# A change to a kernel

A Trainium2 kernel in Tile. Each change is traced through the code before it is run; then its result is given, and at the end why.

## The inputs

From the reference program:

~~~python
D_MODEL = 1024
BATCH = 1
SEQ = 256
DEPTH = 1
FOURIER_GROUPS = 4
FOURIER_GROUP_DIM = 128
D_FOURIER = FOURIER_GROUPS * FOURIER_GROUP_DIM
D_CONV = D_MODEL
CONV_WIDTH = 3
N_BRANCHES = 2
D_IN_PROJ = D_FOURIER + 3 * D_CONV + N_BRANCHES * D_MODEL
N_EXPERTS = 16
EC_CAPACITY = 2
D_EXPERT = 2048
N_MOD = 6
RMS_EPS = 1e-6
PLE_DIM = 256
EPS = 1e-6
LRU_WIDTH = 1024
LRU_BLOCKS = 8
LRU_BLOCK = LRU_WIDTH // LRU_BLOCKS
LRU_CONV = 4
LRU_C = 8.0
N_HEADS = 8
HEAD_DIM = 128
N_KV_HEADS = 2
GROUP = N_HEADS // N_KV_HEADS
ATTN_WIDTH = N_HEADS * HEAD_DIM
KV_WIDTH = N_KV_HEADS * HEAD_DIM
IDX_HEADS = 8
IDX_DIM = 64
TOPK_MAX = 256
Q_BLOCK = 128
N_BUCKETS = 32
MAX_DISTANCE = 128
D_FF = 3072
FFN_CONV = 3
IN_SPLITS = (LRU_WIDTH, LRU_WIDTH, ATTN_WIDTH, KV_WIDTH, KV_WIDTH,
             IDX_HEADS * IDX_DIM, IDX_DIM, IDX_HEADS, D_MODEL, D_MODEL)
IN_WIDTH = sum(IN_SPLITS)
DEPTH_3 = 2
N_MIXERS = 3
HEAD_DIM_3 = 64
N_HEADS_3 = D_MODEL // HEAD_DIM_3
D_FF_3 = 2816
def setup_inputs(seed=0):
    out = dict(first_inputs(seed))
    for name, value in second_inputs(seed + 1).items():
        if name != "x":
            out[name + "_2"] = value
    for name, value in third_inputs(seed + 2).items():
        if name != "x":
            out[name + "_3"] = value
    return out
def setup_inputs(seed=0):
    import zlib
    import numpy as np
    out = dict(_drawn_inputs(seed))
    spreads = {}
    factors = {'g_norm_mix': 3.415,
     'b_gate': 7.129,
     'g_norm_moe': 4.852,
     'b_router': 8.0,
     'lru_conv_b_2': 3.728,
     'lru_ba_2': 8.0,
     'lru_bx_2': 8.0,
     'q_norm_2': 7.429,
     'k_norm_2': 7.9,
     'ffn_conv_b_2': 8.0,
     'ple_norm_2': 6.779,
     'ffn1_norm_3': 8.0,
     'mix_norm_3': 8.0,
     'ffn2_norm_3': 8.0,
     'nsa_ck_pe_3': 8.0,
     'swa_sinks_3': 166.33,
     'final_norm_3': 186.408,
     'nsa_cv_pe_3': 8.0}
    for name, (base, spread) in spreads.items():
        noise = np.random.default_rng([zlib.crc32(name.encode()), seed]).standard_normal(out[name].shape)
        drawn = base * np.exp(spread * noise) if base else spread * noise
        out[name] = jnp.asarray(drawn.astype(out[name].dtype))
    for name, factor in factors.items():
        out[name] = (out[name] * factor).astype(out[name].dtype)
    return out
~~~

## The kernel

This version passes the check below. Parts that the changes do not touch are left out, as marked.

~~~python
from contextlib import ExitStack
import numpy as np
import concourse.bass as bass
import concourse.tile as tile
from concourse import mybir
F32 = mybir.dt.float32
F32R = mybir.dt.float32r
AF = mybir.ActivationFunctionType
OP = mybir.AluOpType
AX = mybir.AxisListType
PSUM = bass.MemoryType.PSUM
P = 128
D = 1024
S = 256
# ... lines 15 to 28 left out
    pos, tile_i, at = {}, 0, 0
# ... lines 30 to 41 left out
    for name, (t, at, m) in pos.items():
        rows[t, at:at + m] = given[name].reshape(m, P)
    return rows
def host_constants():
# ... lines 46 to 66 left out
    diag = np.where(k <= q, 0.0, 1.0)
# ... lines 68 to 81 left out
class Stream:
    def __init__(self, kn, slots, wb, cap=4096):
        self.kn, self.cap, self.slots, self.wb = kn, cap, slots, wb
        self.units, self.chunks = [], []
        self.extra, self.extra_n = None, 0
        self.out_perm = self.out_extra = self.out_dense = self.busy = 0
        self.next_dma = self.next_prep = self.next_use = 0
        self.open = None
        self.phase = self.stop = None
        self.owed = []
    def slot(self, name, dt):
        return self.kn.slotp.tile([P, self.cap], dt, name=name, tag="slot", bufs=self.kn.SLOTS)
# ... lines 94 to 138 left out
        at = [i * nk // parts for i in range(parts + 1)]
# ... lines 140 to 157 left out
        kn = self.kn
# ... lines 159 to 191 left out
        kn = self.kn
# ... lines 193 to 242 left out
class Kern:
    SLOTS = 6
    WB = 3
    def __init__(self, ctx, tc, A, out, stages=(1, 2, 3)):
        self.tc, self.nc, self.A, self.out, self.stages = tc, tc.nc, A, out, stages
        nc = self.nc
        self.V, self.SC, self.G, self.T = nc.vector, nc.scalar, nc.gpsimd, nc.tensor
        self.slotp = ctx.enter_context(tc.tile_pool(name="slots", bufs=1))
        self.fx = ctx.enter_context(tc.tile_pool(name="fixed", bufs=1))
        self.ps = ctx.enter_context(tc.tile_pool(name="ps", bufs=1, space=PSUM))
        self.dram = ctx.enter_context(tc.tile_pool(name="scratch", bufs=1, space=bass.MemoryType.DRAM))
        ctx.enter_context(tc.manual_schedule())
        self.st = Stream(self, self.SLOTS, self.WB)
        self.late, self.tails = [], []
        self.fine = False
        self.clock = 0
        self.bgs = []
        self.norm = None
    def pool(self, name, side="left"):
        return self.tc.tile_pool(name=name, bufs=1, side=side, reuse_waits="tile")
# ... lines 263 to 266 left out
        return self.ps.tile([P, 512], F32, name=name, tag="A", bufs=8)
    psB = psA
    def mm(self, out, lhsT, rhs, start, stop):
        self.nc.tensor.matmul(out, lhsT, rhs, start=start, stop=stop, skip_group_check=True)
    def col(self, name, i):
        t, at, n = self.pos[name]
        assert i < n
        return self.PT[:, t * P + at + i:t * P + at + i + 1]
    def cols(self, name, i0=0, n=None):
        t, at, m = self.pos[name]
        n = m - i0 if n is None else n
        return self.PT[:, t * P + at + i0:t * P + at + i0 + n]
    def split(self, hi, lo, src, scale=None):
        if scale is None:
            self.SC.activation(hi, src, AF.Copy)
            self.V.tensor_tensor(lo, src, hi, op=OP.subtract)
        else:
            self.SC.activation(hi, src, AF.Copy, scale=scale)
            self.V.scalar_tensor_tensor(lo, src, scale, hi, op0=OP.mult, op1=OP.subtract)
# ... lines 286 to 290 left out
    def lin_fm(self, w, x, ps, start=True, stop=True, fs=(0, 1), cut=None):
        wh, wl = w
        xh, xl = x
        nk = wh.shape[1]
        whole = cut is None and stop
        for k0, k1 in self.cuts(nk, cut):
            for f in fs:
                o = ps[:, f * 256:(f + 1) * 256]
                c = slice(f * P, (f + 1) * P)
                if self.fine and cut is None and f == 1 and nk == 8:
                    self.tick()
                for k in range(k0, k1):
                    self.mm(o, wh[:, k, c], xh[:, k, :], start and k == 0 and (f == fs[0] or whole), False)
                    self.mm(o, wh[:, k, c], xl[:, k, :], False, False)
                    self.mm(o, wl[:, k, c], xh[:, k, :], False, stop and k == nk - 1)
    def lin_tm(self, w, x, ps, cut=None):
# ... lines 307 to 309 left out
        for k0, k1 in self.cuts(nk, cut):
            for t in range(2):
# ... lines 312 to 315 left out
                for k in range(k0, k1):
                    self.mm(o, xh[:, k, c], wh[:, k, :], k == 0 and (t == 0 or cut is None), False)
                    self.mm(o, xh[:, k, c], wl[:, k, :], False, False)
                    self.mm(o, xl[:, k, c], wh[:, k, :], False, k == nk - 1)
    def after(self, f):
        self.late.append(f)
    def advance(self, n):
        todo, rest = self.late[:n], self.late[n:]
        keep = []
        self.late = []
        for f in todo:
            g = f if hasattr(f, "__next__") else f()
            if hasattr(g, "__next__"):
                try:
                    (self.tails if next(g) else keep).append(g)
                except StopIteration:
                    pass
        self.late = keep + rest + self.late
    def tick(self):
        self.clock += 1
        self.advance(len(self.late))
        for g in self.tails:
            next(g)
        self.late, self.tails = self.tails + self.late, []
# ... lines 340 to 342 left out
    def step(self, products, evac=None, now=False):
        if self.fine:
            products()
            if self.norm is not None:
                self.norm.pe_step()
            if now:
                for _ in evac():
                    pass
                evac = None
            self.tick()
            if evac is not None:
                g = evac()
                if g is not None:
                    next(g, None)
                    self.late.append(g)
            return
        n = len(self.late)
        self.clock += 2
        products()
        if self.norm is not None:
            self.st.settle()
            self.norm.pe_step()
        self.advance(n)
        if now:
            evac()
        elif evac is not None:
            self.late.append(evac)
        self.st.settle()
        for g in self.tails:
            next(g)
        self.late, self.tails = self.tails + self.late, []
        self.background()
# ... lines 375 to 380 left out
    def flush(self):
        while self.late or self.tails:
            self.late, self.tails = self.tails + self.late, []
            self.advance(len(self.late))
    def drain(self, g):
        while g in self.bgs:
            n = len(self.late)
            try:
                next(g)
            except StopIteration:
# ... lines 391 to 403 stand in the diff
        else:
            for f in range(2):
                kn.SC.activation(sq[:, f * 256:(f + 1) * 256], x2[:, f * 256:(f + 1) * 256], AF.Square, scale=self.gain(2 * self.n + f))
        if self.n == 3 and self.late:
            self.last = sq
        elif self.n:
            kn.G.tensor_tensor(self.acc, self.acc, sq, op=OP.add)
        self.n += 1
# ... lines 412 to 417 stand in the diff
                c = (i % 2) * 256 + t * P
                kn.mm(ps[:, t:t + 1], (self.acc, self.last)[i // 2][:, c:c + P], kn.ones[:, 0:1], i == 0, i == n - 1)
        return ps[:, 0:2]
    def root(self, m, n=D):
        kn = self.kn
        ms = kn.fx.tile([P, 2], F32, name="ms", tag="ms", bufs=2)
        kn.V.tensor_scalar(ms, m, 1.0 / n, EPS, op0=OP.mult, op1=OP.add)
        rc = kn.fx.tile([P, 2], F32, name="rc", tag="rc", bufs=4)
        kn.G.tensor_tensor(rc, ms, kn.nhalf[:, 0:2], op=OP.pow)
        return rc
    def columns(self):
        self.rc = self.root(self.mean())
    def rows(self, rc=None):
        kn = self.kn
        rc = self.rc if rc is None else rc
        ps = kn.psB("rps")
        for t in range(2):
            kn.mm(ps[:, t * P:(t + 1) * P], rc[:, t:t + 1].to_broadcast([P, P]), kn.ident, True, True)
        rb = kn.fx.tile([P, 256], F32, name="rb", tag="rb", bufs=2)
        kn.SC.activation(rb, ps[:, 0:256], AF.Copy)
        self.rb = rb
        return rb
# ... lines 440 to 445 stand in the diff
        self.state += 1
    @property
# ... lines 448 to 453 stand in the diff
        self.first.kn = kn
        self.state = self.n = 0
        self.owed = []
        self.ps = kn.psB("nps")
    def pair(self, x2):
        kn = self.kn
        sq = kn.fx.tile([P, 512], F32, name="nacc", tag="nacc", bufs=2)
        kn.SC.activation(sq, x2, AF.Square)
        self.owed.append((self.n, sq))
        self.n += 1
        if self.n < 3:
            self.add()
    def add(self):
        j, sq = self.owed.pop(0)
        for f in range(2):
            k = 2 * j + f
            for t in range(2):
                c = f * 256 + t * P
                self.kn.mm(self.ps[:, 2 * t:2 * t + 2], sq[:, c:c + P], self.sums[:, k, :], k == 0 and t == 0, k == 7)
    def columns(self):
        kn = self.kn
# ... lines 475 to 477 left out
        r1 = self.first.rc = self.root(m[:, 0])
        m2 = kn.fx.tile([P, 2], F32, name="m2", tag="ms", bufs=2)
        kn.V.tensor_tensor(m2, m[:, 1], r1, op=OP.mult)
        kn.V.tensor_tensor(m2, m2, r1, op=OP.mult)
        r2 = self.root(m2)
        self.rc = kn.fx.tile([P, 2], F32, name="r12", tag="rc", bufs=4)
        kn.V.tensor_tensor(self.rc, r1, r2, op=OP.mult)
    def rows(self, rc=None):
        kn = self.kn
        super().rows()
        rb = self.first.rows()
        def scale():
            for h in range(4):
                yield
                for k in (2 * h, 2 * h + 1):
                    kn.V.scalar_tensor_tensor(kn.xT[:, k, :], kn.xT[:, k, :], self.g1(k), rb, op0=OP.mult, op1=OP.mult)
        kn.bgs.append(scale())
class Next:
    def __init__(self, kn, gain, norm=None, at=None):
        self.kn, self.gain = kn, gain
        self.hi, self.lo = (kn.act("xgh"), kn.act("xgl")) if at is None else (at[:, 0], at[:, 1])
        self.norm = norm or Norm(kn)
    def pair(self, j):
        kn = self.kn
# ... lines 502 to 507 stand in the diff
def load_rows(kn, pool, t0, t1, q):
    rows = pool.tile([P, t1 - t0, P], F32, name=f"rows{t0}")
    n = kn.used[t0] if t1 == t0 + 1 else P
    q.dma_start(rows[:n], kn.A["rows"][t0:t1, :n, :].rearrange("t r p -> r t p"))
    for t in range(t0, t1):
        kn.rows[t] = rows[:, t - t0, :]
def setup(kn, pool):
    nc, A = kn.nc, kn.A
    kn.pos, n = row_layout()
    fx = kn.fx
    kn.used = [0] * n
    for t, at, m in kn.pos.values():
        kn.used[t] = at + m
    kn.rows = {}
    kn.xin = kn.bigp.tile([P, 2, D], F32, name="xin", tag="big")
# ... lines 523 to 526 left out
    kn.ident = fx.tile([P, P], F32, name="ident")
    nc.scalar.dma_start(kn.ident, A["const_ident"])
    kn.ones = fx.tile([P, 4], F32, name="ones")
    nc.vector.memset(kn.ones, 1.0)
    kn.nhalf = fx.tile([P, 8], F32, name="nhalf")
    nc.gpsimd.memset(kn.nhalf, -0.5)
    kn.PT = fx.tile([P, (n - 1) * P + kn.used[-1]], F32, name="PT")
    kn.identr = fx.tile([P, P], F32R, name="identr")
    kn.xT = fx.tile([P, 8, S], F32, name="xT")
def params(kn, t):
    ps = kn.psB("pt")
    n = kn.used[t]
    kn.T.transpose(ps[:, :n], kn.rows[t][:n, :], kn.ident[:n, :n])
    kn.V.tensor_copy(kn.PT[:, t * P:t * P + n], ps[:, :n])
def turn_x(kn):
    for j in range(4):
        ps = kn.psB("xps")
        for f in range(2):
            for t in range(2):
                kn.T.transpose(ps[:, f * 256 + t * P:f * 256 + (t + 1) * P], kn.xin[:, t, (2 * j + f) * P:(2 * j + f + 1) * P], kn.ident)
        kn.V.tensor_copy(kn.xT[:, 2 * j:2 * j + 2, :].rearrange("p a b -> p (a b)"), ps)
def flat(ap):
    return ap.rearrange("p a b -> p (a b)")
# ... lines 550 to 585 left out
def plan_experts(kn):
    st, A = kn.st, kn.A
    kn.ue = {}
    for e in range(16):
        for nm in ("w_gate_e", "w_up_e"):
            W = A[nm][0, e].rearrange("(c p i) n -> c p (i n)", p=P, i=2)
            for c in range(4):
                kn.ue[e, nm, c] = st.rows(2, 2, 2048, W[c])
        W = A["w_down_e"][0, e].rearrange("(c p i) n -> c p (i n)", p=P, i=4)
# ... lines 595 to 598 left out
class Blocks:
    def __init__(self, tiles):
        self.tiles = tiles
# ... lines 602 to 604 left out
def block_one(kn, outer):
    nc, A, st, V, SC, G = kn.nc, kn.A, kn.st, kn.V, kn.SC, kn.G
    modp = outer.enter_context(kn.pool("mods"))
    with ExitStack() as ctx:
# ... lines 609 to 612 left out
        def act(name, dt=F32R):
            return pool.tile([P, 8, S], dt, name=name, tag="act", bufs=6)
        def half_act(name):
            return pool.tile([P, 2, 2, S], F32R, name=name, tag="half", bufs=2)
# ... lines 617 to 623 left out
        def ada(c):
# ... lines 625 to 631 left out
            part = pool.tile([P, 512], F32, name="part", tag="part", bufs=2)
# ... lines 633 to 645 left out
        rc = nrm.root(ms)
# ... lines 647 to 678 left out
        def u_unit(j):
            ps = kn.psA()
            w = st.take(kn.u1["u", j])
            def evac():
# ... lines 683 to 759 left out
        for j in range(8):
            ps = kn.psA()
            w = st.take(kn.u1["g", j])
            def evac(ps=ps, j=j):
# ... lines 764 to 772 left out
        for j in range(4):
# ... lines 774 to 777 left out
            def half(pa=pa, ga=ga):
                V.tensor_tensor(flat(ga), pa, flat(ga), op=OP.mult)
            def evac(pb=None, j=j, ga=ga, gb=gb):
# ... lines 781 to 795 left out
    for j in range(4):
        ps = kn.psA()
        w = st.take(kn.u1["wo", j])
        def evac(ps=ps, j=j):
# ... lines 800 to 810 left out
class Route:
    def __init__(self, kn, outer, nrm, par):
        V = kn.V
        self.kn, self.nrm = kn, nrm
        self.ohp = outer.enter_context(kn.pool("ohp")).tile([P, 2, 512], F32, name="ohp")
        self.ctx = ExitStack()
        rp = self.pool = self.ctx.enter_context(kn.pool("route"))
        self.wa, br, self.iot = par
        self.af = af = rp.tile([P, 8], F32, name="af")
        V.tensor_scalar(af, kn.mod[:, 32:40], 1.0, None, op0=OP.add)
        V.tensor_tensor(af, af, kn.cols("g_norm_moe"), op=OP.mult)
        self.brow = rp.tile([P, 16], F32, name="brow")
        self.ab = rp.tile([P, 2, 8], F32, name="ab")
        ab0 = rp.tile([P, 16], F32, name="ab0")
        V.tensor_copy(ab0[:, 0:8], af)
        V.tensor_copy(ab0[:, 8:16], kn.mod[:, 24:32])
        self.pts = []
        self.lq = None
        def rows():
            ps = kn.psB("brps")
            for k in range(8):
                kn.mm(ps[0:16, 0:1], self.wa[:, k, :], kn.mod[:, 24 + k:25 + k], k == 0, k == 7)
            V.tensor_tensor(self.wa, self.wa, af[:, :, None].to_broadcast([P, 8, 16]), op=OP.mult)
            V.tensor_tensor(br, br, ps[0:16, 0:1], op=OP.add)
            yield
            ps = kn.psB("brps")
            kn.mm(ps[:, 0:16], br.to_broadcast([16, P]), kn.ident[0:16, 0:16], True, True)
            V.tensor_copy(self.brow, ps[:, 0:16])
        def order():
            ps = kn.psB("abT")
            kn.T.transpose(ps[0:16, 0:P], ab0, kn.ident)
            r16 = rp.tile([16, P], F32, name="r16")
            V.tensor_copy(r16, ps[0:16, 0:P])
            yield
            ps = kn.psB("abp")
            for f in range(2):
                for i in range(2):
                    kn.mm(ps[64 * f:64 * f + 64, 16 * i:16 * i + 16], r16.rearrange("r (m i) -> r i m", i=2)[:, i, :], kn.ident[0:16, 0:16], True, True)
            for f in range(2):
                o = slice(64 * f, 64 * f + 64)
                for n in range(2):
                    V.tensor_copy(self.ab[o, n, :].rearrange("p (c i) -> p c i", i=2),
                                  ps[o, 0:32].rearrange("p (i n c f) -> p n f c i", i=2, n=2, f=2)[:, n, f])
        kn.after(rows)
        kn.after(order)
    def pair(self, j):
        kn = self.kn
        if j == 0:
            self.lq = kn.psB("lq")
        if j == 3:
            self.nrm.columns()
        ps = kn.psA("htp")
        at = [(k, t) for k in (2 * j, 2 * j + 1) for t in range(2)]
        for k, t in at:
            kn.mm(self.lq[:, t * 16:(t + 1) * 16], kn.xT[:, k, t * P:(t + 1) * P], self.wa[:, k, :], k == 0 and t == 0, k == 7)
        for k, t in at:
            kn.T.transpose(ps[:, t * 256 + (k % 2) * P:t * 256 + (k % 2 + 1) * P], kn.xT[:, k, t * P:(t + 1) * P], kn.ident)
        self.pts.append(ps)
def experts(kn, route, outer, more):
    nc, A, st, V, SC, G = kn.nc, kn.A, kn.st, kn.V, kn.SC, kn.G
    mod, xT = kn.mod, kn.xT
    with ExitStack() as ctx:
        ohp = route.ohp
        with route.ctx:
            rp = route.pool
            rc = route.nrm.rc
# ... lines 877 to 948 left out
        acc = [kn.psA("moeacc") for _ in range(4)]
# ... lines 950 to 962 left out
        follow = kn.follow = None
        for e in range(16):
# ... lines 965 to 985 left out
            for c in range(4):
                ch = kn.ue[e, "w_down_e", c]
                w = st.view(ch)
                for h in range(2):
                    for i in range(4):
                        kn.mm(py[h][32 * i:32 * i + 32, :], hT[:, i, 32 * c:32 * c + 32], w[:, i, h * 512:(h + 1) * 512], c == 0, c == 3)
                st.free(ch)
            y = pool.tile([P, D], F32, name="y", tag="y", bufs=2)
            SC.activation(y[:, 0:512], py[0], AF.Copy)
# ... lines 995 to 998 left out
        if more:
            follow = kn.follow = Next(kn, lambda k: g12[:, k:k + 1], TwoNorms(kn, lambda k: kn.col("g_final", k), sums), xg)
        for j in range(4):
            for f in range(2):
                k = 2 * j + f
                V.scalar_tensor_tensor(xT[:, k, :], acc[j][:, f * 256:(f + 1) * 256], mod[:, 40 + k:41 + k], xT[:, k, :], op0=OP.mult, op1=OP.add)
            if follow is not None:
                follow.pair(j)
# ... lines 1007 to 1028 left out
def ffn(kn, plan, nx, gated, add, nxt, lend=0):
    st, sizes = kn.st, plan["sizes"]
    last = len(sizes) - 1
    hs, acc, cur = {}, None, {}
    follow = None
    for it in plan["order"]:
        if it[0] in ("gate", "up"):
# ... lines 1036 to 1039 left out
            if it[0] == "gate":
                cur["g"] = ps
                kn.step(lambda: kn.lin_fm(w, nx.x, ps, cut=(2, 4, 6) if p == 0 else None))
            else:
                if q == 0:
                    hs[g] = (kn.act("hh"), kn.act("hl")) if g != 1 else (kn.act2("hh"), kn.act2("hl"))
                def evac(p=p, q=q, g=g, pg=cur["g"], pu=ps):
                    o = slice(2 * q, 2 * q + 2)
                    t = yield from gated(p, pg, pu)
                    yield
                    kn.SC.activation(hs[g][0][:, o, :], t, AF.Copy)
                    kn.V.tensor_tensor(hs[g][1][:, o, :], t, hs[g][0][:, o, :], op=OP.subtract)
                kn.step(lambda: kn.lin_fm(w, nx.x, ps), evac)
        else:
            _, g, j, u = it
            if g == last - 1 and j == 0:
                st.slots -= lend
            if acc is None:
                acc = [kn.psA("acc") for _ in range(4)]
            if g == last and j == 0:
                kn.flush()
                follow = nxt()
            w = st.take(u)
            n = sizes[g]
            x = (hs[g][0][:, :n], hs[g][1][:, :n])
# ... lines 1065 to 1071 stand in the diff
    st = kn.st
    u = kn.u2 = {}
    W = kn.A["w_in_2"][0]
    kw = lambda a, b: W[:, a:b].rearrange("(k p) n -> p k n", p=P)
    o_ki = 4096
    u["ki"] = st.unit(3, 8, 256, [((0, P), (0, 64), kw(o_ki, o_ki + 64)), ((0, P), (64, 256), kw(o_ki, o_ki + 192))])
# ... lines 1078 to 1080 left out
def plan_two(kn):
# ... lines 1082 to 1086 left out
    W = A["w_in_2"][0]
    o_q, o_k, o_v, o_qi, o_ga, o_gb = 2048, 3072, 3328, 3584, 4168, 5192
    col = dict(q=(W, o_q), lx=(W, 0), lg=(W, 1024), ga=(W, o_ga), gb=(W, o_gb), qi=(W, o_qi), k=(W, o_k), v=(W, o_v), lb=(A["w_lru_br_2"][0], 0))
    def add(key):
        w, c = col[key[0] if isinstance(key, tuple) else key]
        u[key] = st.linear(ph, w, 0, 8, c + 256 * (key[1] if isinstance(key, tuple) else 0))
# ... lines 1093 to 1107 left out
    kn.ffn2 = plan_ffn(st, ph, A["w_up_2"][0], 3072, A["w_down_2"][0])
# ... lines 1109 to 1111 left out
def prepare_two(kn, pool):
    nc, A, V, SC = kn.nc, kn.A, kn.V, kn.SC
    fx = kn.fx
# ... lines 1115 to 1124 left out
    ps = kn.psB("t5")
    kn.mm(ps[0:8, 0:384], rbt, oh, True, True)
# ... lines 1127 to 1130 left out
    kn.t5 = scr
    sp = kn.sp4 = fx.tile([P, 8], F32, name="sp4")
# ... lines 1133 to 1135 left out
    SC.activation(t[0], t[0], AF.Sigmoid, scale=-1.0)
    V.tensor_scalar(t[1], t[0], -1.0, 2.0, op0=OP.mult, op1=OP.add)
    V.reciprocal(t[1], t[1])
    V.tensor_tensor(t[0], t[0], t[1], op=OP.mult)
    V.tensor_tensor(t[1], t[0], t[0], op=OP.mult)
    V.tensor_scalar(t[2], t[1], 1.0 / 17, 1.0 / 15, op0=OP.mult, op1=OP.add)
    for n in (13, 11, 9, 7, 5, 3, 1):
        V.tensor_tensor(t[2], t[2], t[1], op=OP.mult)
        V.tensor_scalar(t[2], t[2], 1.0 / n, None, op0=OP.add)
    V.tensor_tensor(t[2], t[2], t[0], op=OP.mult)
    V.tensor_scalar(t[3], lam, -1.0, 0.0, op0=OP.mult, op1=OP.max)
    V.scalar_tensor_tensor(sp, t[2], 2.0, t[3], op0=OP.mult, op1=OP.add)
    V.tensor_scalar(sp, sp, 4.0, None, op0=OP.mult)
def mixer_two(kn, nx):
    nc, A, st, V, SC, G = kn.nc, kn.A, kn.st, kn.V, kn.SC, kn.G
    u = kn.u2
    xT, act = kn.xT, kn.act
    with ExitStack() as ctx:
        pool = ctx.enter_context(kn.pool("two"))
        def ring(name, tag, bufs, dt=F32):
# ... lines 1156 to 1160 left out
        norm = nx.norm
        kn.norm = norm
        p3 = lambda ps: ps.rearrange("p (a b) -> p a b", a=2)
        def unit(key, products, evac=None, x=None, **kw):
# ... lines 1165 to 1213 left out
        def recurrence():
            for q in range(4):
# ... lines 1216 to 1219 left out
                pss = []
# ... lines 1221 to 1288 left out
        def bias_rows(g):
            W = h4("W4")
            nc.gpsimd.dma_start(W, bass.AP(tensor=kn.t5.tensor, offset=kn.t5.offset + 4 * g * P * 384 + 127, ap=[[383, P], [P * 384, 4], [1, S]]))
            return W
        def index():
            todo = [(t, hp) for t in range(2) for hp in range(4)]
            pend = []
            while todo or pend:
                now = []
# ... lines 1298 to 1321 left out
        def part(g, t):
# ... lines 1323 to 1329 left out
            pss = []
# ... lines 1331 to 1388 left out
        unit("ki", kn.lin_fm, ki_evac, cut=4)
        for j in range(2):
            unit(("qi", j), kn.lin_fm, qi_evac(j))
        V.tensor_tensor(rc2, norm.rc, norm.rc, op=OP.mult)
        att = attention()
        kn.bgs.append(att)
        unit(("lx", 0), kn.lin_fm, lx_evac(0))
        unit("k", kn.lin_tm, head_norm(flat(kT), kn.col("k_norm_2", 0)))
# ... lines 1397 to 1400 left out
        def sig_evac(dst, j):
            def run(ps):
                m = dst[:, 2 * j:2 * j + 2, :]
                V.tensor_tensor(m, p3(ps), norm.rb2, op=OP.mult)
                yield
                SC.activation(flat(m), flat(m), AF.Sigmoid)
            return run
        def q_unit(j):
            unit(("q", j), kn.lin_tm, head_norm(flat(qT[:, 2 * j:2 * j + 2, :]), kn.col("q_norm_2", 0)))
        for key in u["middle"]:
            n, j = key if isinstance(key, tuple) else (key, 0)
            if n == "lx":
                unit(key, kn.lin_fm, lx_evac(j))
            elif n == "q":
                q_unit(j)
            elif n == "v":
                unit(key, kn.lin_tm, v_evac)
            else:
                unit(key, kn.lin_fm, sig_evac(m1, j))
        yh, yl = act("yh"), act("yl")
        for j in range(4):
            def lg_evac(ps, j=j):
                o = slice(2 * j, 2 * j + 2)
# ... lines 1424 to 1426 left out
                V.tensor_tensor(p3(t), p3(ps), norm.rb2, op=OP.mult)
# ... lines 1428 to 1431 left out
                G.tensor_tensor(t, t, flat(ua[:, o, :]), op=OP.mult)
                SC.activation(yh[:, o, :], p3(t), AF.Copy)
                yield
                V.tensor_tensor(yl[:, o, :], p3(t), yh[:, o, :], op=OP.subtract)
            unit(("lg", j), kn.lin_fm, lg_evac)
        gb = None
        for key in u["later"]:
            n, j = key
            if n == "lb":
                if j == 0:
                    kn.flush()
                def lb_evac(ps, j=j):
                    m = flat(m1[:, 2 * j:2 * j + 2, :])
                    V.tensor_tensor(m, ps, m, op=OP.mult)
                unit(key, kn.lin_fm, lb_evac, x=(yh, yl))
            else:
                if gb is None:
                    gb = act("gb", F32)
                unit(key, kn.lin_fm, sig_evac(gb, j))
# ... lines 1451 to 1454 left out
        for j in range(4):
            def evac(ps, j=j):
                o = slice(2 * j, 2 * j + 2)
                t = ring("mt", "k2", 4)
                V.tensor_tensor(t, ps, flat(gb[:, o, :]), op=OP.mult)
                V.tensor_tensor(t, t, flat(m1[:, o, :]), op=OP.add)
                kn.split(mh[:, o, :], ml[:, o, :], p3(t))
# ... lines 1462 to 1468 stand in the diff
    for j, un in enumerate(units):
        w = kn.st.take(un)
        ps = kn.psA()
        def evac(ps=ps, j=j):
            o = flat(kn.xT[:, 2 * j:2 * j + 2, :])
            kn.V.tensor_tensor(o, ps, o, op=OP.add)
            follow.pair(j)
        kn.step(lambda: kn.lin_fm(w, x, ps, cut=6 if j == 0 else None), evac)
    kn.flush()
def ffn_two(kn, nx):
    V, SC, G = kn.V, kn.SC, kn.G
    with ExitStack() as ctx:
        kn.open_act2(ctx)
        pool = ctx.enter_context(kn.pool("ffn2"))
        kn.norm = nx.norm
        p3 = lambda ps: ps.rearrange("p (a b) -> p a b", a=2)
        def gated(p, pg, pu):
            rb2 = nx.norm.rb2
# ... lines 1487 to 1492 left out
            for f in range(2):
                SC.activation(t[:, f, :], g[:, f, 2:258], AF.Copy, scale=kn.col("ffn_conv_w_2", 48 + 2 * p + f))
            yield
            for f in range(2):
                k = 2 * p + f
                for i in (1, 0):
                    V.scalar_tensor_tensor(t[:, f, :], g[:, f, i:i + 256], kn.col("ffn_conv_w_2", 24 * i + k), t[:, f, :], op0=OP.mult, op1=OP.add)
                SC.activation(t[:, f, :], t[:, f, :], AF.Gelu_apprx_tanh, bias=kn.col("ffn_conv_b_2", k))
# ... lines 1501 to 1509 stand in the diff
    pin = pool.tile([P, 2, 256], F32, name="pin")
    nc.gpsimd.dma_start(pin, A["p_2"][0, 0].rearrange("(t p) n -> p t n", p=P))
    kn.pT = [pool.tile([P, 2, S], F32R, name=f"pT{i}") for i in range(2)]
    def run():
        for _ in range(4):
            yield
        ps = kn.psB("pT")
        for f in range(2):
            for t in range(2):
                kn.T.transpose(ps[:, f * 256 + t * P:f * 256 + (t + 1) * P], pin[:, t, f * P:(f + 1) * P], kn.ident)
        yield
        kn.split(*kn.pT, ps.rearrange("p (a b) -> p a b", a=2))
    kn.bgs.append(run())
def ple_two(kn, nx, nxt):
    nc, A, st, V, SC, G = kn.nc, kn.A, kn.st, kn.V, kn.SC, kn.G
    u = kn.u2
    with ExitStack() as ctx:
        pool = ctx.enter_context(kn.pool("ple"))
        p3 = lambda ps: ps.rearrange("p (a b) -> p a b", a=2)
        sg = pool.tile([P, 8, S], F32, name="sg")
        kn.norm = nx.norm
        for j in range(4):
            w = st.take(u["pg", j])
            ps = kn.psA()
            def evac(ps=ps, j=j):
                t = sg[:, 2 * j:2 * j + 2, :]
                V.tensor_tensor(t, p3(ps), nx.norm.rb2, op=OP.mult)
                SC.activation(t, t, AF.Sigmoid)
            kn.step(lambda: kn.lin_fm(w, nx.x, ps, cut=(2, 4, 6) if j == 0 else None), evac)
        follow = nxt()
        wh, wl = st.take(u["pp"])
        for j in range(4):
            ps = kn.psA()
            def evac(ps=ps, j=j):
                o = slice(2 * j, 2 * j + 2)
                V.tensor_tensor(sg[:, o, :], p3(ps), sg[:, o, :], op=OP.mult)
                V.tensor_tensor(kn.xT[:, o, :], kn.xT[:, o, :], sg[:, o, :], op=OP.add)
                if j:
                    follow.pair(j - 1)
            c = slice(j * 256, (j + 1) * 256)
            kn.step(lambda: kn.lin_fm((wh[:, :, c], wl[:, :, c]), kn.pT, ps), evac, now=True)
        follow.pair(3)
        kn.flush()
    return follow
def plan_three(kn):
# ... lines 1555 to 1557 left out
    u = kn.u3 = {}
    for i in range(2):
        u["f1", i] = plan_ffn(st, ph, A["ffn1_w_gu_3"][i], 2816, A["ffn1_w_down_3"][i])
        if i == 0:
            W = A["nsa_w_in_3"][0]
# ... lines 1563 to 1569 left out
        else:
            W = A["swa_w_in_3"][0]
# ... lines 1572 to 1579 left out
def swiglu(kn, plan, nx, nxt, lend=0):
    V, SC, G = kn.V, kn.SC, kn.G
    with ExitStack() as ctx:
        kn.open_act2(ctx)
        pool = ctx.enter_context(kn.pool("ffn3"))
        kn.norm = nx.norm
        p3 = lambda ps: ps.rearrange("p (a b) -> p a b", a=2)
        def gated(p, pg, pu):
            rb2 = nx.norm.rb2
            t = pool.tile([P, 2, S], F32, name="t", tag="t", bufs=3)
            V.tensor_tensor(t, p3(pg), rb2, op=OP.mult)
            tu = pool.tile([P, 2, S], F32, name="tu", tag="tu", bufs=3)
            V.tensor_tensor(tu, p3(pu), rb2, op=OP.mult)
            SC.activation(t, t, AF.Silu)
# ... lines 1594 to 1602 stand in the diff
    u, act = kn.u3, kn.act
    nsa = i == 0
    ns = 2 if nsa else 1
    with ExitStack() as ctx:
        kn.open_act2(ctx)
        pool = ctx.enter_context(kn.pool("three"))
        norm = nx.norm
        kn.norm = norm
        kn.fine, kn.idle = True, False
        def ring(name, tag, bufs, dt=F32):
# ... lines 1613 to 1630 left out
        def transposed(d, n, h0s):
            pss = []
            for h0 in h0s:
                ps = kn.psB("tn")
                for h in range(2):
                    for t in range(2):
                        c = (t * n + h0 + h) * P
                        kn.T.transpose(ps[:, h * 256 + t * P:h * 256 + (t + 1) * P], d[:, c:c + P], kn.ident)
                pss.append(ps.rearrange("p (h t) -> p h t", h=2))
            return pss
        def turned(d, n, put):
            last = None
            for h0 in range(0, n, 2):
                if last:
                    put(h0 - 2, last)
                last = transposed(d, n, (h0,))[0]
                yield
            put(n - 2, last)
        def twice():
            return pool.tile([P, 1024], F32, name="rd", tag="rd", bufs=2)
        def rope(ps, n, rc):
            x = ring("rx", "rk", 4)
            for t in range(2):
                c = slice(t * 256, t * 256 + n * 64)
                SC.activation(x[:, c], ps[:, c], AF.Copy, scale=rc[:, t:t + 1])
            yield
            v = lambda a: a.rearrange("p (t c) -> p t c", t=2)[:, :, 0:n * 64].rearrange("p t (h d) -> p t h d", d=64)
            b = lambda lo, hi: tab[:, :, None, lo:hi].to_broadcast([P, 2, n, hi - lo])
            y, z = ring("ry", "rk", 4), ring("rz", "rk", 4)
            x4, y4, z4 = v(x), v(y), v(z)
            G.tensor_tensor(y4[:, :, :, 0:32], x4[:, :, :, 32:64], b(64, 96), op=OP.mult)
            G.tensor_tensor(y4[:, :, :, 32:64], x4[:, :, :, 0:32], b(96, 128), op=OP.mult)
# ... lines 1663 to 1670 left out
        def q_evac(j):
            def run(ps):
                if "rcq" not in box:
                    box["rcq"] = keep("rcq", [P, 2])
                    V.tensor_scalar(box["rcq"], norm.rc, 0.125, None, op0=OP.mult)
# ... lines 1676 to 1686 left out
        def k_evac(n, c0):
            def run(ps):
# ... lines 1689 to 1694 left out
                KH, KL = box["K"]
                def put(b, p3):
                    hi = KH[:, b:b + 2, c0:c0 + 256]
# ... lines 1698 to 1708 left out
        if nsa:
# ... lines 1710 to 1729 left out
            def compress(d, which):
                pss = transposed(d, 4, (0, 2))
# ... lines 1732 to 1855 left out
        def scores():
            for n, (j, t) in enumerate(parts):
# ... lines 1858 to 1860 left out
                KH, KL = box["K"]
# ... lines 1862 to 1868 left out
                def scale(j=j, t=t, nk=nk, Pt=Pt, sm=sm, nm=nm):
# ... lines 1870 to 1898 left out
                for a0 in range(0, 4, 2 if wide else 4):
                    pss = []
# ... lines 1901 to 1926 left out
        def values():
# ... lines 1928 to 1932 left out
            state = dict(po=None)
            pend, last, out = [], [], []
            def add(lhsT, T, first, end):
                for h in range(2):
                    kn.mm(state["po"][64 * h:64 * h + 64, 0:256], lhsT, T[:, 256 * h:256 * h + 256], first, end)
            while chunks or pend or last or out:
# ... lines 1939 to 1953 left out
                for c, T in last:
                    if c["first"]:
                        state["po"] = kn.psB("po")
                    j, t = c["j"], c["t"]
                    g = j if nsa else j // 2
                    if nsa and c["last"]:
                        add(vcz[:, j // 2, 2 * (j % 2) + t, :], box["T"][:, (j // 2) * 512:(j // 2 + 1) * 512], False, False)
                    add(vv[:, c["kb"], c["s"], g * 64:(g + 1) * 64], T, c["first"], c["last"])
                    if c["last"]:
                        out.append((c, state["po"]))
                last = Ts
                pend = []
                while len(pend) < (2 if kn.idle else 1) and chunks and len(soft) > chunks[0]["n"] and have["v"] == ns and (not nsa or have["cmp"] > chunks[0]["j"] // 2):
                    c = chunks.pop(0)
                    pt = kn.psB("pt")
                    for a in range(4):
                        kn.T.transpose(pt[:, a * P:(a + 1) * P], soft[c["n"]][:, a, c["s"], c["kb"] * P:(c["kb"] + 1) * P], kn.ident)
                    pend.append((c, pt))
                    have["pv"] += c["last"]
# ... lines 1973 to 1976 left out
        if nsa:
            def v_evac(s):
                def run(ps):
                    for t in range(2):
                        SC.activation(vv[:, t, s - 1, :], ps[:, t * 256:(t + 1) * 256], AF.Copy, scale=norm.rc[:, t:t + 1])
                    have["v"] += 1
                return run
            def gt_evac(ps):
                g = ring("gt", "rk", 4)
                SC.activation(g[:, 0:256], ps[:, 0:256], AF.Copy)
                yield
                pg = kn.psB("pg")
                for t in range(2):
                    kn.T.transpose(pg[:, t * P:(t + 1) * P], g[:, t * P:(t + 1) * P], kn.ident)
                yield
                for t in range(2):
                    SC.activation(gts[:, t, :], pg[:, t * P + 80:(t + 1) * P], AF.Sigmoid, scale=norm.rc[:, t:t + 1])
# ... lines 1994 to 1996 left out
            for key in u["order", 0]:
# ... lines 1998 to 2003 left out
                elif n == "gt":
                    unit(key, lambda w, x, ps, cut: kn.lin_fm(w, x, ps, fs=(0,)), gt_evac)
                elif n == "k":
# ... lines 2007 to 2009 left out
        else:
            def kv_evac(ps):
                for t in range(2):
                    SC.activation(vv[:, t, 0, :], ps[:, t * 256 + P:t * 256 + 256], AF.Copy, scale=norm.rc[:, t:t + 1])
# ... lines 2014 to 2019 left out
        kn.idle = True
        def until(c, n):
            while have[c] < n:
                kn.tick()
                st.ahead(4)
        follow = None
# ... lines 2026 to 2032 stand in the diff
                st.ahead(1)
                st.settle()
                st.stop = st.next_prep
            m = 1 if j == 3 else 2
            for c in range(0, 4, m):
                pss = [kn.psA("wo") for _ in range(m)]
                def evac(pss=pss, j=j, c=c):
                    if j < 3:
                        yield
                    for d, ps in enumerate(pss, c):
                        o = flat(kn.xT[:, 2 * d:2 * d + 2, :])
                        V.tensor_tensor(o, ps, o, op=OP.add)
                        if j == 3 and d:
                            follow.pair(d - 1)
                kn.step(lambda: [kn.lin_fm(tuple(a[:, :, d * 256:(d + 1) * 256] for a in (wh, wl)), x, ps) for d, ps in enumerate(pss, c)], evac, now=j == 3)
        follow.pair(3)
        st.stop = None
        st.back()
        for f in (maxima, run, front):
            kn.bgs.remove(bgs[f])
        assert not kn.bgs
        kn.flush()
        kn.fine = False
    return follow
# ... lines 2057 to 2080 stand in the diff
    kn.st.pump()
    with kn.pool("start") as pool:
        setup(kn, pool)
        params(kn, 0)
        load_rows(kn, pool, 1, len(kn.used), kn.nc.gpsimd)
        params(kn, 1)
        kn.SC.activation(kn.identr, kn.ident, AF.Copy)
        turn_x(kn)
        for _ in prepare_two(kn, pool):
            pass
    nx = Next(kn, gain, at=kn.bigp.tile([P, 2, 8, S], F32R, name="xg", tag="big"))
# ... lines 2092 to 2098 stand in the diff
        y = pool.tile([P, 2, D], F32, name="yo")
        for t in range(2):
            for q in range(2):
# ... lines 2102 to 2111 stand in the diff
        kn = Kern(ctx, tc, A, out, stages)
        if 1 in stages:
            plan_one(kn)
        if "e" in stages:
            plan_experts(kn)
# ... lines 2117 to 2123 left out
        nx = None
        big = ExitStack()
        kn.big = ctx.enter_context(big)
        kn.bigp = big.enter_context(kn.pool("big", "right"))
        if 1 in stages:
            with ExitStack() as outer:
                route = block_one(kn, outer)
                if "e" in stages:
                    experts(kn, route, outer, 2 in stages)
                    nx = kn.follow
        open_act()
        kn.st.phase = 3
        kn.st.pump()
        if 2 in stages:
            if nx is None:
                nx = start_at(kn, lambda k: kn.col("mix_norm_2", k))
            nx = mixer_two(kn, nx)
            big.close()
# ... lines 2142 to 2148 stand in the diff
            return block_three(kn, nx)
        dump(kn)
_INS = ["x", "c", "w_ada", "b_ada", "g_norm_mix", "w_in", "b_gate", "w_fourier", "w_conv", "w_conv_out", "w_o",
        "g_norm_moe", "w_router", "b_router", "w_gate_e", "w_up_e", "w_down_e", "g_final", "p_2", "mix_norm_2",
        "w_in_2", "lru_conv_w_2", "lru_conv_b_2", "lru_wa_2", "lru_ba_2", "lru_wx_2", "lru_bx_2", "lru_lambda_2",
        "q_norm_2", "k_norm_2", "rel_bias_2", "w_lru_br_2", "w_attn_br_2", "w_out_2", "ffn_norm_2", "w_up_2",
        "ffn_conv_w_2", "ffn_conv_b_2", "w_down_2", "ple_norm_2", "w_ple_gate_2", "w_ple_proj_2", "ffn1_norm_3",
        "ffn1_w_gu_3", "ffn1_w_down_3", "mix_norm_3", "ffn2_norm_3", "ffn2_w_gu_3", "ffn2_w_down_3", "nsa_w_in_3",
        "nsa_ck_pe_3", "nsa_ck_w1_3", "nsa_ck_w2_3", "nsa_cv_pe_3", "nsa_cv_w1_3", "nsa_cv_w2_3", "nsa_w_out_3",
        "swa_w_in_3", "swa_sinks_3", "swa_w_out_3", "final_norm_3"]
_OUTS = [((1, 256, 1024), "float32")]
def kernel(**inputs):
# ... lines 2161 to 2170 left out
    outs = [nc.dram_tensor(f"out_{i}_dram", s, mybir.dt.from_np(np.dtype(d)), kind="ExternalOutput").ap() for i, (s, d) in enumerate(_OUTS)]
# ... lines 2172 to 2175 left out
~~~

## The check

Each version is built for the chip and then run in the instruction-level simulator with its race detector on. The run must end, and the outputs must be finite and agree with the reference within bounds. A version can fail by a data race, a semaphore race, a deadlock, NaN or inf, wrong values, a read of memory that it has not written, or a refusal by the build. The simulator fills memory that was never written with NaN and refuses most reads of bytes that still belong to an earlier tile. Tile gives a tile its slot at its first write; tiles of one tag take their slots in the order in which the code first writes them, while other ready work may be reordered; a deadlock over slots is found when the kernel is built.

## Change 1, to the kernel above

~~~diff
--- before.py
+++ after.py
@@ -391,13 +391,29 @@
                 self.bgs.remove(g)
             self.advance(n)
 class Norm:
-    def __init__(self, kn, gain=None, late=False):
-        self.kn, self.gain, self.late, self.last = kn, gain, late, None
+    def __init__(self, kn, gain=None, late=False, wants="cr", fold=False):
+        self.kn, self.gain, self.late, self.last, self.wants, self.fold = kn, gain, late, None, wants, fold
         self.acc = kn.fx.tile([P, 512], F32, name="nacc", tag="nacc", bufs=2)
         self.n = 0
-        self.state = 0
+        self.state = -1 if fold else 0
+    def part(self, x1, f):
+        kn = self.kn
+        a = self.acc[:, 0:256]
+        if f == 0:
+            kn.G.tensor_tensor(a, a, self.acc[:, 256:512], op=OP.add)
+            self.sq = kn.fx.tile([P, 512], F32, name="nsq", tag="nsq", bufs=1)
+        sq = self.sq[:, f * 256:(f + 1) * 256]
+        kn.SC.activation(sq, x1, AF.Square)
+        if f and self.late:
+            self.last = sq
+        else:
+            kn.G.tensor_tensor(a, a, sq, op=OP.add)
     def pair(self, x2):
         kn = self.kn
+        if self.n == 3 and self.fold:
+            for f in range(2):
+                self.part(x2[:, f * 256:(f + 1) * 256], f)
+            return
         sq = self.acc if self.n == 0 else kn.fx.tile([P, 512], F32, name="nsq", tag="nsq", bufs=1)
         if self.gain is None:
             kn.SC.activation(sq, x2, AF.Square)
@@ -412,6 +428,11 @@
     def mean(self):
         kn = self.kn
         ps = kn.psB("nps")
+        if self.fold:
+            for i, a in enumerate((self.acc, self.last) if self.late else (self.acc,)):
+                for t in range(2):
+                    kn.mm(ps[:, t:t + 1], a[:, t * P:(t + 1) * P], kn.ones[:, 0:1], i == 0 and t == 0, i == self.late)
+            return ps[:, 0:2]
         for t in range(2):
             n = 4 if self.late else 2
             for i in range(n):
@@ -440,6 +461,8 @@
     def pe_step(self):
         if self.state == 0:
             self.columns()
+            if "r" not in self.wants:
+                self.kn.norm = None
         elif self.state == 1:
             self.rows()
             self.kn.norm = None
@@ -448,6 +471,7 @@
     def rb2(self):
         return self.rb[:, None, :].to_broadcast([P, 2, 256])
 class TwoNorms(Norm):
+    wants = "cr"
     def __init__(self, kn, g1, sums):
         self.kn, self.g1, self.sums = kn, g1, sums
         self.first = Norm.__new__(Norm)
@@ -502,6 +526,13 @@
         for k in (2 * j, 2 * j + 1):
             kn.split(self.hi[:, k, :], self.lo[:, k, :], kn.xT[:, k, :], self.gain(k))
         self.norm.pair(flat(kn.xT[:, 2 * j:2 * j + 2, :]))
+    def part(self, k):
+        kn = self.kn
+        kn.split(self.hi[:, k, :], self.lo[:, k, :], kn.xT[:, k, :], self.gain(k))
+        if self.norm.fold:
+            self.norm.part(kn.xT[:, k, :], k % 2)
+        elif k % 2:
+            self.norm.pair(flat(kn.xT[:, k - 1:k + 1, :]))
     @property
     def x(self):
         return self.hi, self.lo
@@ -1065,7 +1096,14 @@
             def evac(j=j):
                 add(j, acc[j])
                 follow.pair(j)
-            kn.step(lambda: kn.lin_fm(w, x, acc[j], start=g == 0, stop=g == last), evac if g == last else None, now=g == last and j == 3)
+            def half(f):
+                kn.lin_fm(w, x, acc[3], start=False, fs=(f,))
+                add(3, acc[3], f)
+                follow.part(6 + f)
+            if g == last and j == 3:
+                kn.step(lambda: [half(f) for f in range(2)])
+            else:
+                kn.step(lambda: kn.lin_fm(w, x, acc[j], start=g == 0, stop=g == last), evac if g == last else None)
     kn.flush()
     return follow
 def plan_two_first(kn):
@@ -1462,7 +1500,7 @@
             unit(("ab", j), kn.lin_fm, evac, x=(box["o"][:, 0], box["o"][:, 1]))
         st.back()
         kn.flush()
-        follow = Next(kn, lambda k: kn.col("ffn_norm_2", k))
+        follow = Next(kn, lambda k: kn.col("ffn_norm_2", k), Norm(kn, wants="r", fold=True))
         project_out(kn, [u["wo", j] for j in range(4)], (mh, ml), follow)
     return follow
 def project_out(kn, units, x, follow):
@@ -1501,9 +1539,10 @@
             yield
             G.tensor_tensor(t, t, tu, op=OP.mult)
             return t
-        def add(j, ps):
+        def add(j, ps, f=None):
             o = flat(kn.xT[:, 2 * j:2 * j + 2, :])
-            V.tensor_tensor(o, ps, o, op=OP.add)
+            c = slice(0, 512) if f is None else slice(f * 256, (f + 1) * 256)
+            V.tensor_tensor(o[:, c], ps[:, c], o[:, c], op=OP.add)
         return ffn(kn, kn.ffn2, nx, gated, add, lambda: Next(kn, lambda k: kn.col("ple_norm_2", k)))
 def ple_input(kn, pool):
     nc, A = kn.nc, kn.A
@@ -1594,9 +1633,10 @@
             yield
             G.tensor_tensor(t, t, tu, op=OP.mult)
             return t
-        def add(j, ps):
+        def add(j, ps, f=None):
             o = flat(kn.xT[:, 2 * j:2 * j + 2, :])
-            V.scalar_tensor_tensor(o, ps, 0.5, o, op0=OP.mult, op1=OP.add)
+            c = slice(0, 512) if f is None else slice(f * 256, (f + 1) * 256)
+            V.scalar_tensor_tensor(o[:, c], ps[:, c], 0.5, o[:, c], op0=OP.mult, op1=OP.add)
         return ffn(kn, plan, nx, gated, add, nxt, lend)
 def mixer_three(kn, nx, i):
     nc, A, st, V, SC, G = kn.nc, kn.A, kn.st, kn.V, kn.SC, kn.G
@@ -2026,7 +2066,7 @@
         for j in range(4):
             until("out", 2 * j + 2)
             if j == 3:
-                follow = Next(kn, lambda k: kn.col("ffn2_norm_3", 8 * i + k))
+                follow = Next(kn, lambda k: kn.col("ffn2_norm_3", 8 * i + k), Norm(kn, wants="r", fold=True))
             wh, wl = st.take(u["wo", i, j])
             x = (box["o"][:, 0, 2 * j:2 * j + 2], box["o"][:, 1, 2 * j:2 * j + 2])
             if j == 3:
@@ -2057,24 +2097,48 @@
 class Last:
     def __init__(self, kn):
         self.kn = kn
-        self.norm = Norm(kn, late=True)
+        self.norm = Norm(kn, late=True, fold=True)
+        self.diag = kn.act("diag", F32).rearrange("p a s -> p (a s)")[:, 0:8 * P].rearrange("p (k n) -> p k n", k=8)
+        for k in range(8):
+            kn.SC.activation(self.diag[:, k, :], kn.ident, AF.Copy, scale=kn.col("final_norm_3", k))
     def pair(self, j):
         kn = self.kn
         self.norm.pair(flat(kn.xT[:, 2 * j:2 * j + 2, :]))
+    def part(self, k):
+        self.norm.part(self.kn.xT[:, k, :], k % 2)
     def finish(self):
         kn = self.kn
         kn.norm = None
-        for k in range(8):
-            kn.SC.activation(kn.xT[:, k, :], kn.xT[:, k, :], AF.Copy, scale=kn.col("final_norm_3", k))
+        y = kn.act("yo", F32).rearrange("p a s -> p (a s)").rearrange("p (t d) -> p t d", t=2)
+        o = kn.out.rearrange("b (t p) d -> p (b t) d", p=P)
+        pss = {}
+        def turn(k, t):
+            q = k // 4
+            if k % 4 == 0:
+                pss[q, t] = kn.psB("ops")
+            kn.mm(pss[q, t][:, (k % 4) * P:(k % 4 + 1) * P], kn.xT[:, k, t * P:(t + 1) * P], self.diag[:, k, :], True, True)
+        for k in range(4):
+            turn(k, 0)
         self.norm.columns()
-        dump(kn, self.norm.rc)
+        rc = self.norm.rc
+        for t, q in ((0, 0), (1, 0), (0, 1), (1, 1)):
+            if (t, q) != (0, 0):
+                for k in range(4 * q, 4 * q + 4):
+                    turn(k, t)
+            c = slice(q * 512, (q + 1) * 512)
+            if t:
+                kn.V.tensor_scalar(y[:, t, c], pss[q, t], rc[:, t:t + 1], None, op0=OP.mult)
+                kn.nc.sync.dma_start(o[:, t, c], y[:, t, c])
+            else:
+                kn.SC.activation(y[:, t, c], pss[q, t], AF.Copy, scale=rc[:, t:t + 1])
+                kn.nc.scalar.dma_start(o[:, t, c], y[:, t, c])
 def block_three(kn, nx):
     for i in range(2):
-        nx = swiglu(kn, kn.u3["f1", i], nx, lambda: Next(kn, lambda k: kn.col("mix_norm_3", 8 * i + k)), 1 - i)
+        nx = swiglu(kn, kn.u3["f1", i], nx, lambda: Next(kn, lambda k: kn.col("mix_norm_3", 8 * i + k), Norm(kn, wants="c")), 1 - i)
         kn.big.close()
         nx = mixer_three(kn, nx, i)
         nx = swiglu(kn, kn.u3["f2", i], nx,
-                    (lambda: Next(kn, lambda k: kn.col("ffn1_norm_3", 8 + k))) if i == 0 else (lambda: Last(kn)))
+                    (lambda: Next(kn, lambda k: kn.col("ffn1_norm_3", 8 + k), Norm(kn, wants="r", fold=True))) if i == 0 else (lambda: Last(kn)))
     nx.finish()
 def start_at(kn, gain):
     kn.st.phase = 3
@@ -2092,7 +2156,7 @@
     for j in range(4):
         nx.pair(j)
     return nx
-def dump(kn, rc=None):
+def dump(kn):
     kn.V.tensor_copy(kn.xT[:, 0, 0:1], kn.xT[:, 0, 0:1])
     with kn.pool("dump") as pool:
         o = kn.out.rearrange("b (t p) d -> p (b t) d", p=P)
@@ -2102,10 +2166,7 @@
                 ps = kn.psB("ops")
                 for i in range(4):
                     kn.T.transpose(ps[:, i * P:(i + 1) * P], kn.xT[:, 4 * q + i, t * P:(t + 1) * P], kn.ident)
-                if rc is None:
-                    kn.SC.activation(y[:, t, q * 512:(q + 1) * 512], ps, AF.Copy)
-                else:
-                    kn.SC.activation(y[:, t, q * 512:(q + 1) * 512], ps, AF.Copy, scale=rc[:, t:t + 1])
+                kn.SC.activation(y[:, t, q * 512:(q + 1) * 512], ps, AF.Copy)
             kn.nc.sync.dma_start(o[:, t, :], y[:, t, :])
 def build(tc, A, out, stages=(1, "e", 2, 3)):
     with ExitStack() as ctx:
@@ -2142,7 +2203,7 @@
             with kn.pool("plein") as pool:
                 ple_input(kn, pool)
                 nx = ffn_two(kn, nx)
-                nx = ple_two(kn, nx, lambda: Next(kn, lambda k: kn.col("ffn1_norm_3", k)))
+                nx = ple_two(kn, nx, lambda: Next(kn, lambda k: kn.col("ffn1_norm_3", k), Norm(kn, wants="r", fold=True)))
         if 3 in stages:
             if 2 not in stages:
                 nx = start_at(kn, lambda k: kn.col("ffn1_norm_3", k))
~~~

### Trace

1. Diff inventory, in order.
- `Norm.__init__`: adds `wants` and `fold`; `state` starts at -1 when folding.
- `Norm.part`: folds `acc[:, 256:512]` into `acc[:, 0:256]`, takes a tile of tag `nsq` (bufs=1), and squares one 256-column half. With `late`, the second half becomes `self.last`.
- `Norm.pair`: with `n == 3` and `fold`, calls `part` twice.
- `mean`: the fold branch reads only 256 columns of `acc`, plus `last`.
- `pe_step`, `TwoNorms.wants`: no rows when `r` is not wanted.
- `Next.part`: splits one k and passes it to the norm.
- `ffn`: the last down unit calls `half(0)`, `half(1)` inside `products`, with no `evac`.
- `mixer_two`, `mixer_three`, `block_three`, `ple_two`: new Norm arguments.
- Both `add`: a column slice.
- `Last`: `late=True, fold=True`, `diag` and `yo` from `kn.act`, matmuls by scaled diagonals, four output DMAs. `dump` loses `rc`.

2. `pe_step` with state -1. Is `rb2` ready for the first gated evac? Step 0 (gate) only raises the state to 0, step 1 (up) runs `columns` and appends the evac, and step 2 runs `rows` before `self.advance(n)`. The evac reads `norm.rb` only in that `advance`, so it is ready. The default state 0 is one step earlier.

3. `part` called in order, as from `pair(3)` in `project_out`. Pairs 0, 1, 2 leave chunks 0, 2, 4 in `acc[:, 0:256]` and chunks 1, 3, 5 in the right half. `part(f=0)` adds the right half to the left, then chunk 6; `part(f=1)` adds chunk 7. The left half then holds all eight. The fold is right provided that it comes after pair 2.

4. The fold branch of `mean`. For i=0, t=0 the start flag clears the bank's bits; t=1 has start False and meets a clear bit at column 1, so it overwrites, as the Trainium skill's PSUM page states. For `late`, i=1 adds `last` where both bits are set. `i == self.late` is 1 == True. Shapes [P,128] by [P,1] give [P,1]. Nothing fails here.

5. `half(f)`: `kn.lin_fm(w, x, acc[3], start=False, fs=(f,))`. All matmuls of the last group accumulate onto bits set by earlier groups; the same was so with `start=g == 0` False, given more than one group. For f=0 the vector engine reads columns 0:256 of the bank, then TensorE writes columns 256:512 of the same bank. Is that a collision? Tile orders same-bank accesses of two engines within a tensor, so the second half waits for the read. The slices in `add` match: `o[:, c]`, `ps[:, c]`, `c` = 0:256, then 256:512. This closes.

6. Does `add(3)`/`part(6+f)` now come in the right order against the evac of j=2? `step` outside fine mode: `n = len(self.late)`, `products()`, the norm, `self.advance(n)`, then `self.late.append(evac)`. `mixer_three` resets `kn.fine = False`, so `ffn` takes this path.
- j=0: after `kn.flush()` late is empty; evac0 is appended.
- j=1: products, `advance(1)` runs evac0 giving `pair(0)`; evac1 is appended.
- j=2: products, `advance(1)` gives `pair(1)`; evac2 is appended.
- j=3: `products()` runs `half(0)` and `half(1)`, so `part(6)` and `part(7)`; only then does `advance(1)` run evac2, giving `pair(2)`.
Before the change, `now=True` ran evac3 after `advance(n)`, so pair 3 followed pair 2. The printed `step` never advances `late` ahead of `products`. The bodies of `cuts`, `settle` and `background` are left out; the printed calls for the last unit have `cut` None, and no printed line drains `late` there.

7. Effect for a folding `Next` (`ffn1_norm_3` of layer 1). At `part(6)`, `acc` holds pairs 0 and 1. The fold puts chunks 1 and 3 into the left half, then adds chunks 6 and 7. Then `pair(2)` has n=2, so the fold test is false; it squares 512 columns and adds chunk 4 to the left and chunk 5 to the right. `mean` reads only the left half: chunk 5, that is 128 of 1024 features, is missing from the mean square. The scale of the next norm is then several percent too large, finite but wrong.

8. Non-folding `Next` (`ple_norm_2`, `mix_norm_3`): `part(6)` splits only; `part(7)` calls `norm.pair` with n=2, and the late `pair(2)` has n=3, which without `late` still adds. The sum of four pairs commutes, so this one is right.

9. Effect for `Last`, which has `late=True, fold=True`. `part(0)` in the norm takes tile N1: `self.sq = kn.fx.tile(..., tag="nsq", bufs=1)`. For f=1 the square lands in N1[:, 256:512], and `self.last = sq` keeps it for `mean`. Then evac2 calls `Last.pair(2)`, then `norm.pair` with n=2: `kn.fx.tile([P, 512], F32, name="nsq", tag="nsq", bufs=1)` asks for N2, and `kn.SC.activation(sq, x2, AF.Square)` is its first write.

10. Can N2 get the one slot? N1's last reader is the matmul of `mean` with `a = self.last`, reached through `finish` and `self.norm.columns()`. The square into N2 must wait until that matmul has released N1. In `mean`, the matmuls for i=0 read `self.acc` first on the same in-order TensorE queue. The last writer of `acc[:, 0:256]` is the GpSimd add of `pair(2)`, `kn.G.tensor_tensor(self.acc, self.acc, sq, op=OP.add)`, which reads N2. The cycle is: square into N2, release of N1, matmul of `last`, matmul of `acc`, add, square into N2. No other buffer serves tag `nsq`. In the base, `last` was pair 3's tile, requested after pair 2's had been consumed, so no later request preceded `mean`.

11. Remaining places. `TwoNorms` never receives `fold`; its `Next` is used through `pair` only, so `self.norm.fold` is not read. `wants` is a class attribute there. `finish` overwrites nothing in `xT`; diagonal products into separate column blocks with start True clear bits, not data, and no block accumulates. Each `ops` bank is read by one engine. `kn.act("diag")` and `kn.act("yo")` are written before they are read; the number of slots of `act` is left out, so their pressure cannot be counted.

12. Weighing. Two consequences follow from one order: a missing chunk in the folded sum, seen only in a run, and the `nsq` slot cycle at `Last`, fixed by code order on every schedule. Slot cycles are found while the kernel is built, so it is met first. The forecast is a deadlock over tag `nsq`; if an unseen line ran evac2 before `products`, both would vanish.

Verdict before the run: it deadlocks (chance of passing: 8 in 100).

### Result

The version deadlocked.

~~~text
DeadlockException: Deadlock detected!
Tile nsq_20762 (needed by I-20763, InstActivation from kernel.py::419) is waiting for a slot of tag 'nsq' (without tag= or offset=, a tile's tag is its name) of pool 'fixed' (bufs=1); all of that tag's slots are held by nsq_20738.
If the tiles on a line above must be live at the same time, raise bufs= for their tag or give some of them another tag.
  line 2233, in kernel: with tile.TileContext(nc) as tc:
~~~

## Trying a fix

Steps 6, 9 and 10 found it: nsq_20762 is the tile of `pair(2)`, whose Square at kernel.py::419 is I-20763; nsq_20738, kept as `self.last`, holds the only buffer. The repair must run evac 2 before `half(0)`, which also restores chunk 5 from step 7.

~~~diff
--- before.py
+++ after.py
@@ -1104,5 +1104,5 @@
                 kn.step(lambda: [half(f) for f in range(2)])
             else:
-                kn.step(lambda: kn.lin_fm(w, x, acc[j], start=g == 0, stop=g == last), evac if g == last else None)
+                kn.step(lambda: kn.lin_fm(w, x, acc[j], start=g == 0, stop=g == last), evac if g == last else None, now=g == last and j == 2)
     kn.flush()
     return follow
~~~

With `now` at j == 2, `advance(n)` runs evac 1 and then evac 2 runs at once, so pairs 0, 1 and 2 precede `half(0)`. The GpSimd add frees each `nsq` tile before `part` takes the next, and the fold finds all six chunks. No tile is added. The remaining risk is what the deadlock hid: the slots behind `kn.act("diag")` and `kn.act("yo")`, and the left-out plan order. The single cause makes passing likely. Chance of passing: 88 in 100.

The patched version passed the check.

The run confirms that the order is buildable and the values hold; the patched version was not run on a chip. The patch cures the fault. It gives up evac 2's deferral by one step, also for the non-folding norms of step 8, which did not need that. A `kn.flush()` before the j=3 step would likewise serve. "The repair must run evac 2 before `half(0)`" is too strict: before `part(6)` is enough.

## Why change 1 failed

The deciding rule comes from the code and the build's slot accounting: where all slots of a tag are held, a new tile of it can never be first written if the release of each held tile depends on that new tile; here `bufs=1` gives one slot. Before the change, `now=True` ran the last evac after `self.advance(n)`, so `pair(2)` had taken and left its tile before the one that `self.last` keeps.

On a chip. The build stops while the instructions are being ordered, so no program exists and nothing reaches a chip.

The trace in hindsight. The forecast was right. Step 6 decided it, by listing that `products()` precedes the advance that runs evac2; steps 9 and 10 followed that to the slot cycle. The result settles step 12's doubt: no left-out line ran evac2 before `products`. Step 7's second fault stands in the failing code but was not run, since the build stops first; the patched version does not have it, because `pair(2)` now precedes the fold. Step 11 left the slots of `act` uncounted; the patched version keeps both `kn.act` tiles and passes, so they fit.

To carry over. When work moves from a deferred evac into `products` of the same `step`, list which evacs are still in `late` at that moment, and check for each that it neither needs a slot that the moved work keeps held until after that evac (with `bufs=1` one held tile is enough) nor adds to an accumulator the moved work has already folded.
